# A change to a kernel

A Trainium2 kernel in raw Bass for eight cores. Each change is traced through the code before it is run; then its result is given, and at the end why.

## The inputs

From the reference program:

~~~python
D_MODEL = 1024
BATCH = 16
SEQ = 2048
DEPTH = 2
HEAD_DIM_A = 64
N_HEADS_A = 6
D_A = N_HEADS_A * HEAD_DIM_A
HEAD_DIM_B = 96
N_HEADS_B = 4
D_B = N_HEADS_B * HEAD_DIM_B
POOL_WINDOWS = (2, 4, 8, 16)
N_GROUPS_C = len(POOL_WINDOWS)
GROUP_DIM_C = 64
D_C = N_GROUPS_C * GROUP_DIM_C
D_MIX = D_A + D_B + D_C
D_IN = 2 * D_A + 2 * D_B + D_C
CONV_WIDTH = 31
CHUNK = 128
D_FF = ((8 * D_MODEL // 3 + 255) // 256) * 256
RMS_EPS = 1e-6
LN_EPS = 1e-5
kernel_name = "hybrid_conv_gmlp_pool_block"
def setup_inputs(seed: int = 0) -> dict:
    key = jax.random.key(seed)
    ks = jax.random.split(key, 20)
    n = lambda k, shape, s: jax.random.normal(k, shape, jnp.float32) * s
    L = DEPTH
    return {
        "x": n(ks[0], (BATCH, SEQ, D_MODEL), 1.0),
        "norm1_g": 1.0 + n(ks[1], (L, D_MODEL), 0.02),
        "w_in": n(ks[2], (L, D_MODEL, D_IN), D_MODEL ** -0.5),
        "conv_w": n(ks[3], (L, CONV_WIDTH, D_A), CONV_WIDTH ** -0.5),
        "conv_b": n(ks[4], (L, D_A), 0.01),
        "conv_ln_g": 1.0 + n(ks[5], (L, D_A), 0.02),
        "conv_ln_b": n(ks[6], (L, D_A), 0.01),
        "w_pw": n(ks[7], (L, D_A, D_A), D_A ** -0.5),
        "sg_ln_g": 1.0 + n(ks[8], (L, D_B), 0.02),
        "sg_ln_b": n(ks[9], (L, D_B), 0.01),
        "w_s": n(ks[10], (L, N_HEADS_B, CHUNK, CHUNK), CHUNK ** -0.5),
        "b_s": 1.0 + n(ks[11], (L, N_HEADS_B, CHUNK), 0.02),
        "w_pool": n(ks[12], (L, N_GROUPS_C, GROUP_DIM_C, GROUP_DIM_C), GROUP_DIM_C ** -0.5),
        "pool_scale": 1.0 + n(ks[13], (L, D_C), 0.02),
        "w_out": n(ks[14], (L, D_MIX, D_MODEL), D_MIX ** -0.5),
        "norm2_g": 1.0 + n(ks[15], (L, D_MODEL), 0.02),
        "w_gate_up": n(ks[16], (L, D_MODEL, 2 * D_FF), D_MODEL ** -0.5),
        "w_down": n(ks[17], (L, D_FF, D_MODEL), D_FF ** -0.5),
        "final_g": 1.0 + n(ks[18], (D_MODEL,), 0.02),
    }
~~~

## The kernel

This version passes the check below. Parts that the changes do not touch are left out, as marked.

~~~python
from collections import deque
import numpy as np
import concourse.bass as bass
import concourse.mybir as mybir
from concourse.bass_utils import run_bass_kernel_spmd
F32 = mybir.dt.float32
BF16 = mybir.dt.bfloat16
AF = mybir.ActivationFunctionType
ALU = mybir.AluOpType
D = 1024
S = 2048
NT = 512
NJ = S // NT
DA = 384
DB = 384
# ... lines 16 to 19 left out
ZH = 16
TB = 16
NBLK = S // TB
NI = 8
NG = DA // NI
ND = 3
RMS_EPS = 1e-6
LN_EPS = 1e-5
N_CORES = 8
CHUNKS = [(0, 6), (6, 6), (12, 6), (18, 4)]
NRING = 3
# ... lines 31 to 43 stand in the diff
        self.ops = []
        self.gen = 0
        self.cnt = 0
        self.waited = {}
        self.dma_rr = 0
        self.dma_vals = {}
    @property
    def semkey(self):
        return ("e", self.name, self.gen)
SEM_LIMIT = 30000
N_DMA_SEMS = {"gpsimd": 20, "sync": 24, "scalar": 4}
class Prog:
    def __init__(self):
        self.eng = {n: Eng(n) for n in ("tensor", "vector", "scalar", "gpsimd", "sync")}
# ... lines 58 to 70 stand in the diff
                self.ranged.append(b)
        elif rng is not None:
            assert b.rng == rng, (key, b.rng, rng)
        return b
    def add(self, engname, fn, reads=(), writes=(), dma=False, final=False):
        e = self.eng[engname]
        deps = {}
        def need(tok):
            if tok is None:
                return
            k, v = tok
            if deps.get(k, 0) < v:
                deps[k] = v
        for b in reads:
            need(b.w)
            for o in b.ov:
                need(o.w)
        for b in writes:
            need(b.w)
            for t in b.r.items():
                need(t)
            for o in b.ov:
                need(o.w)
                for t in o.r.items():
                    need(t)
        if dma:
# ... lines 97 to 119 left out
        e.ops.append((fn, waits, tok, dma))
# ... lines 121 to 131 left out
    def emit(self, nc):
        keys = set()
        for e in self.eng.values():
            for fn, waits, tok, dma in e.ops:
# ... lines 136 to 142 left out
        with nc.Block() as block:
            def mk(e):
                def body(eh):
                    for fn, waits, tok, dma in e.ops:
# ... lines 147 to 149 left out
                        ins.then_inc(sems[tok[0]], 16 if dma else 1)
# ... lines 151 to 164 left out
def build_program(nseq=2, depth=2):
    nc = bass.Bass("TRN2", target_bir_lowering=False)
    P = Prog()
    L = depth
    def din(name, shape):
        return nc.dram_tensor(name, list(shape), F32, kind="ExternalInput").ap()
    x_d = din("x", [nseq, S, D])
    w_a_d = din("w_a", [L, 128, 8, 2 * DA])
    w_uv_d = din("w_uv", [L, 128, 8, 2 * DB])
# ... lines 174 to 184 left out
    pv_d = din("pvec", [128, L, NPV])
    final_g_d = din("final_g", [D])
    out_d = nc.dram_tensor("out", [nseq, S, D], F32, kind="ExternalOutput").ap()
    yd = [nc.dram_tensor("yd%d" % i, [S, DA], BF16, kind="Internal").ap() for i in range(2)]
    base = (nc.sbuf_base + 31) // 32 * 32
    top = nc.sbuf_top
    cur = [base]
    B = P.buf
# ... lines 193 to 195 left out
    def alloc(name, shape, dt):
        nb = nbytes(shape, dt)
        off = cur[0]
        cur[0] += nb
        assert cur[0] <= top, (name, cur[0], top)
        return nc.alloc_sbuf_tensor_at(name, list(shape), dt, offset=off)
    identF = alloc("identF", [128, 128], F32)
    identb = alloc("identb", [128, 128], BF16)
    onesb = alloc("onesb", [128, 128], BF16)
    mhalf = alloc("mhalf", [128, 16], F32)
    invcnt = alloc("invcnt", [128, 2, 16], F32)
    invw = alloc("invw", [128, 2], F32)
    M8 = alloc("M8", [128, NI], F32)
    ocS = alloc("ocS", [128, 2], BF16)
    pv = alloc("pv", [128, L, NPV], F32)
    wsT = alloc("wsT", [128, 4, 128], BF16)
    w_pw = alloc("w_pw_sb", [128, 3, DA], BF16)
    wpl = alloc("wpl", [128, 2, 128], BF16)
    dsp = alloc("dsp", [128, 3, 4, 128], BF16)
    sqr = [alloc("sqr%d" % i, [128, NT], BF16) for i in range(2)]
    r1 = alloc("r1", [128, 16], F32)
    r2 = alloc("r2", [128, 16], F32)
    rF = alloc("rF", [128, 16], F32)
    spf = alloc("spf", [128, 8], F32)
# ... lines 220 to 225 stand in the diff
    class AT:
        def __init__(self, name, off, shape, dt):
            self.name = name
            self.off = off
# ... lines 230 to 238 stand in the diff
    w_z = AT("w_z_sb", 12288, [128, 8, DC], BF16)
    w_uv = AT("w_uv_sb", 16384, [128, 8, 2 * DB], BF16)
    wo = AT("wo", 0, [128, 8, D], BF16)
    xb = [AT("xb%d" % j, 28672 + 8192 * j, [128, 8, NT], BF16) for j in range(NJ)]
    h2T = [AT("h2T%d" % j, 28672 + 8192 * j, [128, 8, NT], BF16) for j in range(NJ)]
    ybT = [AT("ybT%d" % j, 28672 + 8192 * j, [128, 3, NT], BF16) for j in range(NJ)]
    yc = [AT("yc%d" % j, 28672 + 8192 * j + 4096, [128, 2, NT], BF16) for j in range(NJ)]
    toep = AT("toep", 61440, [128, NG, ND, NI, TB], BF16)
    xc = AT("xc", 61440, [128, DA, TB], F32)
    ring = [AT("ring%d" % i, 61440 + 8192 * i, [128, 2, 8, 256], BF16) for i in range(NRING)]
    wd = AT("wd", 86016, [128, 6, D], BF16)
# ... lines 250 to 258 stand in the diff
    sig = [AT("sig%d" % i, 116928 + 1536 * i, [128, DA], F32) for i in range(2)]
# ... lines 260 to 266 stand in the diff
    rbc = AT("rbc", 132288, [128, NT], F32)
    cbB = AT("cbB", 132288, [128, DA], F32)
    XSO = [45056, 61440, 77824, 61440]
    xstage = [[AT("xst%d_%d" % (j, q), XSO[j] + 4096 * q, [128, D], F32) for q in range(4)] for j in range(NJ)]
    gFB = AT("gFB", 94208, [128, D], F32)
    osA = [AT("osA%d" % i, 98304 + 4096 * i, [128, D], F32) for i in range(3)]
    osB = [AT("osB%d" % i, 53248 + 4096 * i, [128, D], F32) for i in range(2)]
    osF = [AT("osF%d" % i, 28672 + 4096 * i, [128, D], F32) for i in range(8)]
    banks = [nc.alloc_psum_tensor("bank%d" % i, [128, 512], F32) for i in range(8)]
    bank_rr = [0]
    def next_bank():
        for _ in range(8):
            i = bank_rr[0] % 8
            bank_rr[0] += 1
            b_ = B("bank", i)
            if b_.w is None or len(b_.r) > 0:
                return banks[i], b_
        raise AssertionError("all PSUM banks are held")
    def dma(q, out, in_, reads=(), writes=(), final=False):
        return P.add(q, lambda e, out=out, in_=in_: e.dma_start(out=out, in_=in_), reads=reads, writes=writes,
                     dma=True, final=final)
    def mm(out, pairs, reads, writes, first=True, last=True):
        def fn(e, out=out, pairs=pairs, first=first, last=last):
            n = len(pairs)
            ins = None
            for i, (l, r) in enumerate(pairs):
                ins = e.matmul(out, l, r, start=(first and i == 0), stop=(last and i == n - 1))
            return ins
        return P.add("tensor", fn, reads=reads, writes=writes)
    def mms(groups, reads, writes):
        def fn(e, groups=groups):
            ins = None
            for out, pairs in groups:
                n = len(pairs)
                for i, (l, r) in enumerate(pairs):
                    ins = e.matmul(out, l, r, start=(i == 0), stop=(i == n - 1))
            return ins
        return P.add("tensor", fn, reads=reads, writes=writes)
# ... lines 305 to 311 left out
    def act_op(out, in_, func, reads, writes, scale=None, bias=None):
        def fn(e, out=out, in_=in_, func=func, scale=scale, bias=bias):
            kw = {}
            if scale is not None:
                kw["scale"] = scale
            if bias is not None:
                kw["bias"] = bias
            return e.activation(out=out, in_=in_, func=func, **kw)
        return P.add("scalar", fn, reads=reads, writes=writes)
    def vec(fn, reads, writes):
        return P.add("vector", fn, reads=reads, writes=writes)
    def pool(fn, reads, writes):
        return P.add("gpsimd", fn, reads=reads, writes=writes)
    def tt(out, in0, in1, op, reads, writes, eng="vector"):
        return P.add(eng, lambda e, out=out, in0=in0, in1=in1, op=op: e.tensor_tensor(out=out, in0=in0, in1=in1, op=op),
                     reads=reads, writes=writes)
    def ts(out, in0, s1, s2, op0, op1, reads, writes, eng="vector"):
        def fn(e, out=out, in0=in0, s1=s1, s2=s2, op0=op0, op1=op1):
            if op1 is None:
                return e.tensor_scalar(out=out, in0=in0, scalar1=s1, scalar2=None, op0=op0)
            return e.tensor_scalar(out=out, in0=in0, scalar1=s1, scalar2=s2, op0=op0, op1=op1)
        return P.add(eng, fn, reads=reads, writes=writes)
    def stt(out, in0, scalar, in1, op0, op1, reads, writes):
        return vec(lambda e, out=out, in0=in0, scalar=scalar, in1=in1, op0=op0, op1=op1:
                   e.scalar_tensor_tensor(out=out, in0=in0, scalar=scalar, in1=in1, op0=op0, op1=op1),
                   reads=reads, writes=writes)
    bg = deque()
    lo = deque()
    done = set()
    def push(fn, tag=None, q=None):
        (bg if q is None else q).append((fn, tag))
    def pop(q):
        fn, tag = q.popleft()
        fn()
        if tag is not None:
            done.add(tag)
    def tick(n=1):
        for _ in range(n):
            if bg:
                pop(bg)
            elif lo:
                pop(lo)
    def need(tag):
        while tag not in done:
            pop(bg)
    def need_lo(tag):
        while tag not in done:
            pop(lo)
    def drain():
        while bg:
            pop(bg)
        while lo:
            pop(lo)
    bC = B("consts")
    bPV = B("pv")
    def pvc(l, i):
        return pv[:, l, i:i + 1]
    def bxT(k, j):
        return B("xT", k, j)
    def bxb(j, k):
        return xb[j].b(k, lo=1024 * k, n=1024)
    def bh2(j, k):
        return h2T[j].b(k, lo=1024 * k, n=1024)
    def jc(j):
        return slice(j * NT, (j + 1) * NT)
    def x_dma(s, j):
        for q in range(4):
# ... lines 379 to 393 stand in the diff
        dma("gpsimd", vconv[:].rearrange("p g d t -> p (g d t)"), conv_t_d[l], [], [vconv.b()])
    def wo_b(i):
        return wo.b(i, lo=(0, 6144, 12288)[i], n=(6144, 6144, 4096)[i])
    def load_wo(l, i):
        k0, k1 = (0, 3, 6)[i], (3, 6, 8)[i]
        dma("gpsimd", wo[:, k0:k1, :], w_out_d[l, :, k0:k1, :], [], [wo_b(i)])
    def ring_b(slot, h):
        return ring[slot].b(h, lo=4096 * h, n=4096)
    def load_ring(l, fp, slot):
        for h in range(2):
            dma("gpsimd", ring[slot][:, h], w_gu_d[l, fp, :, h], [], [ring_b(slot, h)])
    def load_wd(l, ci):
        f0, nf = CHUNKS[ci]
        dma("gpsimd", wd[:, 0:nf, :], w_down_d[l, :, f0:f0 + nf, :], [], [wd.b(ci == len(CHUNKS) - 1, n=nf * 2048)])
# ... lines 408 to 414 stand in the diff
    pool(lambda e: e.tensor_copy(out=identb[:], in_=identF[:]), [bC], [bC])
# ... lines 416 to 436 stand in the diff
    def norm_closures(s, l, j, rt, kind, with_xb):
        st = {}
        sqs = {}
        br = B("r", kind, j)
        def sq(k):
            i = sq_rr[0] % len(sqr)
            sq_rr[0] += 1
            sqs[k] = i
            act_op(sqr[i][:], xT[:, k, jc(j)], AF.Square, [bxT(k, j)], [B("sqr", i)])
        def stat(k):
            if k == 0:
                st["bk"], st["bb"] = next_bank()
# ... lines 449 to 456 left out
            P.add("tensor", fn, reads=[B("sqr", i), bC], writes=[bb])
        def mkxb(k):
            if k % 2 == 0:
                ts(xb[j][:, k, :], xT[:, k, jc(j)], pvc(l, PV_G1 + k), None, ALU.mult, None, [bxT(k, j), bPV], [bxb(j, k)])
            else:
                act_op(xb[j][:, k, :], xT[:, k, jc(j)], AF.Copy, [bxT(k, j), bPV], [bxb(j, k)],
                       scale=pvc(l, PV_G1 + k))
        def fin():
            ts(rt[:, 4 * j:4 * j + 4], st["bk"][:, 0:4], RMS_EPS, None, ALU.add, None, [st["bb"]], [br])
            pool(lambda e: e.tensor_tensor(out=rt[:, 4 * j:4 * j + 4], in0=rt[:, 4 * j:4 * j + 4],
                                           in1=mhalf[:, 0:4], op=ALU.pow), [br, bC], [br])
        def step(k):
            if k >= 2:
                stat(k - 2)
            if k < 8:
                if with_xb:
                    mkxb(k)
                sq(k)
        for k in range(9):
            push(lambda k=k: step(k))
        def last():
            stat(7)
            fin()
        push(last, (kind, s, l, j))
    def split_bcast_closures(s, l, j, rt, kind, sink):
        br = B("r", kind, j)
        bs = B("spl")
        bd = B("dsp")
        def split():
            c = slice(4 * j, 4 * j + 4)
            vec(lambda e: e.tensor_copy(out=spb[:, 0, :], in_=rt[:, c]), [br], [bs])
            tt(spf[:, 0:4], rt[:, c], spb[:, 0, :], ALU.subtract, [br, bs], [bs])
# ... lines 489 to 507 stand in the diff
            bk, bb = next_bank()
            transposes([(bk[:, q * 128:(q + 1) * 128], xstage[j][q][:, k * 128:(k + 1) * 128], identF[:])
                        for q in range(4)], [xstage[j][q].b() for q in range(4)] + [bC], [bb])
            if k % 2 == 0:
                act_op(xT[:, k, jc(j)], bk[:], AF.Copy, [bb], [bxT(k, j)])
            else:
                vec(lambda e, bk=bk, k=k: e.tensor_copy(out=xT[:, k, jc(j)], in_=bk[:]), [bb], [bxT(k, j)])
            tick()
    def fin_store(s, j, stages):
        br = B("r", "rF", j)
        for q in range(4):
            tb = j * 4 + q
            os_ = stages[tb % len(stages)]
            for hf in range(2):
                bk, bb = next_bank()
                transposes([(bk[:, kk * 128:(kk + 1) * 128],
                             xT[:, hf * 4 + kk, j * NT + q * 128:j * NT + (q + 1) * 128], identF[:])
                            for kk in range(4)], [bxT(hf * 4 + kk, j) for kk in range(4)] + [bC], [bb])
                stt(os_[:, hf * 512:(hf + 1) * 512], bk[:], rF[:, 4 * j + q:4 * j + q + 1],
                    gFB[:, hf * 512:(hf + 1) * 512], ALU.mult, ALU.mult, [bb, br, gFB.b()],
                    [os_.b(hf, lo=2048 * hf, n=2048)])
# ... lines 529 to 538 stand in the diff
        return xc.b(b, lo=2048 * b, n=2048)
    def A(s, l, j):
        need(("r1", s, l, j))
        yt = ytok[j % 2]
        for q in range(4):
# ... lines 544 to 557 stand in the diff
        ydt = yd[s % 2]
        byd = B("yd", s % 2, j)
        dma("sync", ydt[j * NT:(j + 1) * NT, :].rearrange("(q p) c -> p q c", p=128), yt[:],
            [yt.b(q, lo=768 * q, n=768) for q in range(4)], [byd])
# ... lines 562 to 568 stand in the diff
            for i in range(NI):
                def f(part=part, i=i):
                    o = toep[:, part * gs:(part + 1) * gs, :, i, :]
# ... lines 572 to 580 stand in the diff
            bk, bb = next_bank()
            groups = []
            for gp in range(4):
                g = 4 * b + gp
# ... lines 585 to 591 stand in the diff
            tick()
    def lna_closures(s, l):
        bst = [B("bna", i) for i in range(4)]
        allx = [xc_b(b) for b in range(12)]
        def stats(t):
            tq, ti = t // 4, t % 4
            vec(lambda e: e.bn_stats(out=bna[:, ti, 0:6], in_=xc[:, :, t]), allx, [bst[ti]])
            vec(lambda e: e.bn_aggr(out=bna[:, ti, 8:10], in_=bna[:, ti, 0:6]), [bst[ti]], [bst[ti]])
        def fin():
            ts(bna[:, :, 10], bna[:, :, 9], LN_EPS, None, ALU.add, None, bst, bst)
            pool(lambda e: e.tensor_tensor(out=bna[:, :, 10], in0=bna[:, :, 10], in1=mhalf[:, 0:4], op=ALU.pow),
                 bst + [bC], bst)
        def app(t):
            ti = t % 4
            ts(xc[:, :, t], xc[:, :, t], bna[:, ti, 8:9], bna[:, ti, 10:11], ALU.subtract, ALU.mult,
               [bst[ti]] + allx, [B("xh", t)])
        for tq in range(4):
            for ti in range(4):
                push(lambda t=4 * tq + ti: stats(t), None, lo)
            push(fin, None, lo)
            for ti in range(4):
                push(lambda t=4 * tq + ti: app(t), ("lna", s, l, tq) if ti == 3 else None, lo)
    def lnt(s, l, tq):
        need_lo(("lna", s, l, tq))
        for ct in range(3):
            bk, bb = next_bank()
# ... lines 618 to 629 stand in the diff
            mm(bk[:, 0:DB], [(xb[j][:, k, q * 128:(q + 1) * 128], w_uv[:, k, DB:2 * DB]) for k in range(8)], rd, [bb])
# ... lines 631 to 661 stand in the diff
            mm(bk[:, 0:DB].rearrange("p (q d) -> p q d", q=4), [(wsT[:, h, :], vn[:, :, hc])],
               [vn.b(q, lo=768 * q, n=768) for q in range(4)] + [B("wsT")], [bb])
            stt(ybt[:, :, hc], bk[:, 0:DB].rearrange("p (q d) -> p q d", q=4), pvc(l, PV_BS + h), ug[:, :, hc],
                ALU.add, ALU.mult, [bb, bPV] + [ug.b(q, lo=768 * q, n=768) for q in range(4)], [ybt.b()])
    def TR(s, l, j):
        for cts in ((0, 1), (2,)):
            bk, bb = next_bank()
            bv = bk.bitcast(BF16)
            transposes([(bv[:, (ct - cts[0]) * 512 + q * 128:(ct - cts[0]) * 512 + (q + 1) * 128],
                         ybt[:, q, ct * 128:(ct + 1) * 128], identb[:]) for ct in cts for q in range(4)],
# ... lines 672 to 678 stand in the diff
        split_bcast_closures(s, l, j, r1, "r1", sink)
    def Z(s, l, j):
        need(("r1bc", s, l, j))
        rd = [bxb(j, k) for k in range(8)] + [w_z.b()]
        if j == 0:
            pool(lambda e: e.memset(zc[:, :, 0:ZH], 0.0), [], [zc.b()])
        else:
            act_op(zc[:, :, 0:ZH], zc[:, :, NT:NT + ZH], AF.Copy, [zc.b()], [zc.b()])
        for m in range(2):
# ... lines 688 to 719 stand in the diff
        y = ya[j % 2]
        for n in range(8):
            nc_ = slice(n * 128, (n + 1) * 128)
            bk, bb = next_bank()
            pairs = [(wo[:, i, nc_], y[:, i, :]) for i in range(3)]
            pairs += [(wo[:, 3 + i, nc_], ybT[j][:, i, :]) for i in range(3)]
            pairs += [(wo[:, 6 + i, nc_], yc[j][:, i, :]) for i in range(2)]
            mm(bk[:], pairs, [y.b(), ybT[j].b(), yc[j].b(), wo_b(0), wo_b(1), wo_b(2)], [bb])
            tt(xT[:, n, jc(j)], xT[:, n, jc(j)], bk[:], ALU.add, [bxT(n, j), bb], [bxT(n, j)])
            tick(2)
    def norm2(s, l, j):
        norm_closures(s, l, j, r2, "r2", False)
        hold = {}
        def sink(bk, bb):
            hold["k"] = (bk, bb)
        split_bcast_closures(s, l, j, r2, "r2", sink)
        def sc(k):
            bk, bb = hold["k"]
            stt(h2T[j][:, k, :], xT[:, k, jc(j)], pvc(l, PV_G2 + k), bk[:], ALU.mult, ALU.mult,
                [bxT(k, j), bb, bPV], [bh2(j, k)])
        for k in range(8):
            push(lambda k=k: sc(k), ("h2", s, l, j) if k == 7 else None)
    def act_b(fi, j):
        return act.b(fi, j, lo=4096 * fi + 1024 * j, n=1024)
    def FFN(s, l, after):
        cnt = [0]
        for ci, (f0, nf) in enumerate(CHUNKS):
            last = ci + 1 == len(CHUNKS)
            if ci == 0:
                order = [(fi, j) for j in range(NJ) for fi in range(2)]
# ... lines 750 to 792 left out
            if ci + 1 < len(CHUNKS):
                load_wd(l, ci + 1)
    for s in range(nseq):
        for l in range(L):
            if l == 0:
                def pre(j, s=s):
                    if s > 0:
                        need(("rF", s - 1, L - 1, j))
# ... lines 801 to 804 left out
                    norm_closures(s, 0, j, r1, "r1", True)
# ... lines 806 to 813 left out
                pre(3)
                A(s, l, 2)
            else:
                load_conv(l)
                A(s, l, 0)
                A(s, l, 1)
                A(s, l, 2)
# ... lines 821 to 871 stand in the diff
                WO(s, l, j)
                norm2(s, l, j)
                if j + 2 < NJ:
                    PW(s, l, j + 2)
            nxt = None
            if l + 1 < L:
                nxt = l + 1
            elif s + 1 < nseq:
                nxt = 0
            def after(nxt=nxt):
                if nxt is not None:
                    load_w_a(nxt)
                    load_w_rest(nxt)
            FFN(s, l, after)
    for j in range(NJ):
        need(("rF", nseq - 1, L - 1, j))
        fin_store(nseq - 1, j, osF)
    assert not bg and not lo
# ... lines 890 to 892 left out
def _get_nc(nseq, depth):
    key = (nseq, depth)
    if key not in _NC_CACHE:
        _NC_CACHE[key] = build_program(nseq=nseq, depth=depth)
    return _NC_CACHE[key]
# ... lines 898 to 900 left out
def _layout(inputs):
# ... lines 902 to 911 left out
    ct = np.zeros((l, NI, TB, NG, ND * TB), np.float32)
# ... lines 913 to 951 left out
~~~

## The check

Each version is built for the chip and then run in the instruction-level simulator with its race detector on. The run must end, and the outputs must be finite and agree with the reference within bounds. A version can fail by a data race, a semaphore race, a deadlock, NaN or inf, wrong values, a read of memory that it has not written, or a refusal by the build. The simulator fills memory that was never written with NaN and refuses most reads of bytes that still belong to an earlier tile.

## Change 1, to the kernel above

~~~diff
--- before.py
+++ after.py
@@ -31,13 +31,14 @@
 PV_G1, PV_G2, PV_LNG, PV_LNB, PV_PS, PV_BS = 0, 8, 16, 19, 22, 24
 NPV = 28
 class Buf:
-    __slots__ = ("name", "w", "r", "rng", "ov")
-    def __init__(self, name, rng=None):
+    __slots__ = ("name", "w", "r", "rng", "ov", "grp")
+    def __init__(self, name, rng=None, grp=None):
         self.name = name
         self.w = None
         self.r = {}
         self.rng = rng
         self.ov = []
+        self.grp = grp
 class Eng:
     def __init__(self, name):
         self.name = name
@@ -58,13 +59,15 @@
         self.bufs = {}
         self.ranged = []
         self.final_tokens = []
-    def buf(self, *key, rng=None):
+    def buf(self, *key, rng=None, grp=None):
         b = self.bufs.get(key)
         if b is None:
-            b = Buf(key, rng)
+            b = Buf(key, rng, grp)
             self.bufs[key] = b
             if rng is not None:
                 for o in self.ranged:
+                    if grp is not None and o.grp == grp:
+                        continue
                     if o.rng[0] < rng[1] and rng[0] < o.rng[1]:
                         o.ov.append(b)
                         b.ov.append(o)
@@ -220,6 +223,7 @@
     spb = alloc("spb", [128, 3, 4], BF16)
     bnv = alloc("bnv", [128, 48], F32)
     bna = alloc("bna", [128, 4, 16], F32)
+    pp0 = alloc("pp0", [128, NT], BF16)
     xT = alloc("xT", [128, 8, S], F32)
     AB = cur[0]
     assert AB + 134336 <= top, (AB, top)
@@ -230,9 +234,9 @@
             self.nb = nbytes(shape, dt)
             self.t = nc.alloc_sbuf_tensor_at(name, list(shape), dt, offset=AB + off)
             assert AB + off + self.nb <= top, name
-        def b(self, *tag, lo=0, n=None):
+        def b(self, *tag, lo=0, n=None, grp=None):
             n = self.nb - lo if n is None else n
-            return B(self.name, *tag, rng=(self.off + lo, self.off + lo + n))
+            return B(self.name, *tag, rng=(self.off + lo, self.off + lo + n), grp=grp)
         def __getitem__(self, k):
             return self.t[k]
     w_a = AT("w_a_sb", 0, [128, 8, 2 * DA], BF16)
@@ -250,9 +254,10 @@
     zc = AT("zc", 86016, [128, 2, ZH + NT], F32)
     zF = AT("zF", 90240, [128, ZH + NT], F32)
     zG = AT("zG", 92352, [128, ZH + NT], F32)
-    pp = AT("pp", 94464, [128, 2, NT], BF16)
+    zF0 = AT("zF0", 94464, [128, NT], F32)
+    pp1 = AT("pp1", 96512, [128, NT], BF16)
     y2 = AT("y2", 98304, [128, NBLK + 2, NG], BF16)
-    silT = AT("silT", 98304, [128, 3, S], BF16)
+    silT = AT("silT", 98304, [128, 3, TB, NBLK], BF16)
     act = AT("act", 98304, [128, 6, S], BF16)
     tsil = [AT("tsil%d" % i, 122880 + 2048 * i, [128, NT], F32) for i in range(2)]
     ytok = [AT("ytok%d" % i, 110784 + 3072 * i, [128, 4, DA], BF16) for i in range(2)]
@@ -260,7 +265,7 @@
     vconv = AT("vconv", 120000, [128, NG, ND, TB], BF16)
     ug = AT("ug", 110784, [128, 4, DB], BF16)
     vg = AT("vg", 113856, [128, 4, DB], F32)
-    vn = AT("vn", 120000, [128, 4, DB], BF16)
+    vn2 = [AT("vn%d" % i, (120000, 126144)[i], [128, 4, DB], BF16) for i in range(2)]
     ybt = AT("ybt", 123072, [128, 4, DB], BF16)
     sgB = AT("sgB", 129216, [128, 2, DB], F32)
     ya = [AT("ya%d" % i, 110784 + 3072 * i, [128, 3, NT], BF16) for i in range(2)]
@@ -379,15 +384,16 @@
             tb = 4 * j + q
             dma("sync", xstage[j][q][:], x_d[s, tb * 128:(tb + 1) * 128, :], [], [xstage[j][q].b()])
     def load_w_a(l):
-        dma("gpsimd", w_a[:, :, DA:2 * DA], w_a_d[l, :, :, DA:2 * DA], [], [w_a.b()])
-        dma("gpsimd", w_a[:, :, 0:DA], w_a_d[l, :, :, 0:DA], [], [w_a.b()])
+        dma("gpsimd", w_a[:, :, DA:2 * DA], w_a_d[l, :, :, DA:2 * DA], [], [w_a.b(1, grp="w_a")])
+        dma("gpsimd", w_a[:, :, 0:DA], w_a_d[l, :, :, 0:DA], [], [w_a.b(0, grp="w_a")])
     def load_w_rest(l):
-        dma("gpsimd", w_uv[:, :, DB:2 * DB], w_uv_d[l, :, :, DB:2 * DB], [], [w_uv.b()])
-        dma("gpsimd", w_uv[:, :, 0:DB], w_uv_d[l, :, :, 0:DB], [], [w_uv.b()])
+        dma("gpsimd", w_uv[:, :, DB:2 * DB], w_uv_d[l, :, :, DB:2 * DB], [], [w_uv.b(1, grp="w_uv")])
+        dma("gpsimd", w_uv[:, :, 0:DB], w_uv_d[l, :, :, 0:DB], [], [w_uv.b(0, grp="w_uv")])
         dma("gpsimd", w_z[:], w_z_d[l], [], [w_z.b()])
         dma("gpsimd", w_pw[:], w_pw_d[l], [], [B("w_pw")])
         dma("gpsimd", wpl[:], w_pool_d[l], [], [B("wpl")])
         dma("gpsimd", wsT[:], w_s_d[l], [], [B("wsT")])
+    def mask_ws():
         pool(lambda e: e.affine_select(out=wsT[:], in_=wsT[:], pattern=[[0, 4], [1, 128]], compare_op=ALU.is_ge,
                                        fill=0.0, base=0, channel_multiplier=-1), [B("wsT"), bC], [B("wsT")])
     def load_conv(l):
@@ -408,7 +414,6 @@
     def bwd(ci):
         return wd.b(ci == len(CHUNKS) - 1, n=CHUNKS[ci][1] * 2048)
     x_dma(0, 0)
-    load_w_a(0)
     pool(lambda e: e.memset(identF[:], 1.0), [], [bC])
     pool(lambda e: e.affine_select(out=identF[:], in_=identF[:], pattern=[[-1, 128]], compare_op=ALU.is_equal,
                                    fill=0.0, base=0, channel_multiplier=1), [bC], [bC])
@@ -416,21 +421,23 @@
     pool(lambda e: e.memset(onesb[:], 1.0), [], [bC])
     pool(lambda e: e.memset(mhalf[:], -0.5), [], [bC])
     pool(lambda e: e.memset(ocS[:], 1.0 / 1024.0), [], [bC])
+    load_w_a(0)
+    dma("sync", pv[:], pv_d, [], [bPV])
     x_dma(0, 1)
     x_dma(0, 2)
-    dma("sync", pv[:], pv_d, [], [bPV])
-    pool(lambda e: e.memset(M8[:], 1.0), [], [bC])
+    bC2 = B("consts2")
+    pool(lambda e: e.memset(M8[:], 1.0), [], [bC2])
     pool(lambda e: e.affine_select(out=M8[:], in_=M8[:], pattern=[[-TB, NI]], compare_op=ALU.is_ge,
-                                   fill=0.0, base=0, channel_multiplier=1), [bC], [bC])
+                                   fill=0.0, base=0, channel_multiplier=1), [bC2], [bC2])
     pool(lambda e: e.affine_select(out=M8[:], in_=M8[:], pattern=[[TB, NI]], compare_op=ALU.is_ge,
-                                   fill=0.0, base=TB - 1, channel_multiplier=-1), [bC], [bC])
+                                   fill=0.0, base=TB - 1, channel_multiplier=-1), [bC2], [bC2])
     for m in range(2):
         pool(lambda e, m=m: e.iota(invcnt[:, m, :], [[1, ZH]], base=1, channel_multiplier=0,
-                                   allow_small_or_imprecise_dtypes=True), [], [bC])
+                                   allow_small_or_imprecise_dtypes=True), [], [bC2])
     for m, p0, w in ((0, 0, 2.0), (0, 64, 4.0), (1, 0, 8.0), (1, 64, 16.0)):
-        ts(invcnt[p0:p0 + 64, m, :], invcnt[p0:p0 + 64, m, :], w, None, ALU.min, None, [bC], [bC])
-        vec(lambda e, m=m, p0=p0, w=w: e.memset(invw[p0:p0 + 64, m:m + 1], 1.0 / w), [], [bC])
-    vec(lambda e: e.reciprocal(out=invcnt[:], in_=invcnt[:]), [bC], [bC])
+        ts(invcnt[p0:p0 + 64, m, :], invcnt[p0:p0 + 64, m, :], w, None, ALU.min, None, [bC2], [bC2])
+        vec(lambda e, m=m, p0=p0, w=w: e.memset(invw[p0:p0 + 64, m:m + 1], 1.0 / w), [], [bC2])
+    vec(lambda e: e.reciprocal(out=invcnt[:], in_=invcnt[:]), [bC2], [bC2])
     load_w_rest(0)
     load_conv(0)
     sq_rr = [0]
@@ -489,19 +496,16 @@
             vec(lambda e: e.tensor_copy(out=spb[:, 1, :], in_=spf[:, 0:4]), [bs], [bs])
             tt(spf[:, 4:8], spf[:, 0:4], spb[:, 1, :], ALU.subtract, [bs], [bs])
             vec(lambda e: e.tensor_copy(out=spb[:, 2, :], in_=spf[:, 4:8]), [bs], [bs])
-        def dia(i):
-            for q in range(4):
-                ts(dsp[:, i, q, :], identb[:], spb[:, i, q:q + 1], None, ALU.mult, None, [bs, bC], [bd])
+        def dia():
+            tt(dsp[:].rearrange("p i q t -> p (i q) t"), identb[:].unsqueeze(1).to_broadcast([128, 12, 128]),
+               spb[:].rearrange("p i q -> p (i q)").unsqueeze(2).to_broadcast([128, 12, 128]), ALU.mult,
+               [bs, bC], [bd], eng="gpsimd")
         def bc():
             bk, bb = next_bank()
             mm(bk[:], [(onesb[:], dsp[:, i].rearrange("p q t -> p (q t)")) for i in range(3)], [bd, bC], [bb])
             sink(bk, bb)
         push(split)
-        push(lambda: dia(0))
-        def dia12():
-            dia(1)
-            dia(2)
-        push(dia12)
+        push(dia)
         push(bc, (kind + "bc", s, l, j))
     def x_tr(s, j):
         for k in range(8):
@@ -529,10 +533,10 @@
                 tick()
             dma("sync", out_d[s, tb * 128:(tb + 1) * 128, :], os_[:],
                 [os_.b(0, lo=0, n=2048), os_.b(1, lo=2048, n=2048)], [], final=True)
-    def y2b(u):
+    def y2b(u, i):
         if u < 0:
             return y2.b("h", n=2 * 2 * NG)
-        return y2.b(u, lo=(2 + 32 * u) * NG * 2, n=32 * NG * 2)
+        return y2.b(u, i, lo=(2 + 32 * u) * NG * 2, n=32 * NG * 2, grp="y2")
     def toep_b(b):
         return toep.b(b, lo=3072 * b, n=3072)
     def xc_b(b):
@@ -544,14 +548,16 @@
             tc_ = slice(q * 128, (q + 1) * 128)
             rc = r1[:, 4 * j + q:4 * j + q + 1]
             br = B("r", "r1", j)
-            rd = [bxb(j, k) for k in range(8)] + [w_a.b()]
-            bk, bb = next_bank()
-            mm(bk[:, 0:DA], [(xb[j][:, k, tc_], w_a[:, k, DA:2 * DA]) for k in range(8)], rd, [bb])
+            rd = [bxb(j, k) for k in range(8)]
+            bk, bb = next_bank()
+            mm(bk[:, 0:DA], [(xb[j][:, k, tc_], w_a[:, k, DA:2 * DA]) for k in range(8)],
+               rd + [w_a.b(1, grp="w_a")], [bb])
             sg = sig[q % 2]
             act_op(sg[:], bk[:, 0:DA], AF.Sigmoid, [bb, br], [sg.b()], scale=rc)
             tick()
             bk, bb = next_bank()
-            mm(bk[:, 0:DA], [(xb[j][:, k, tc_], w_a[:, k, 0:DA]) for k in range(8)], rd, [bb])
+            mm(bk[:, 0:DA], [(xb[j][:, k, tc_], w_a[:, k, 0:DA]) for k in range(8)],
+               rd + [w_a.b(0, grp="w_a")], [bb])
             stt(yt[:, q, :], bk[:, 0:DA], rc, sg[:], ALU.mult, ALU.mult, [bb, br, sg.b()],
                 [yt.b(q, lo=768 * q, n=768)])
             tick()
@@ -562,7 +568,7 @@
         src = ydt.rearrange("(b t) (i g) -> i t b g", t=TB, i=NI)
         for i in range(NI):
             dma("sync", y2[TB * i:TB * (i + 1), 2 + 32 * j:2 + 32 * (j + 1), :], src[i, :, 32 * j:32 * (j + 1), :],
-                [byd], [y2b(j)])
+                [byd], [y2b(j, i)])
     def toep_closures():
         gs = NG // 3
         for part in range(3):
@@ -572,9 +578,9 @@
                     v = vconv[:, part * gs:(part + 1) * gs, :, :]
                     wr = [toep_b(b) for b in range(4 * part, 4 * part + 4)]
                     if i % 2 == 0:
-                        ts(o, v, M8[:, i:i + 1], None, ALU.mult, None, [vconv.b(), bC], wr)
+                        ts(o, v, M8[:, i:i + 1], None, ALU.mult, None, [vconv.b(), bC2], wr)
                     else:
-                        act_op(o, v, AF.Copy, [vconv.b(), bC], wr, scale=M8[:, i:i + 1])
+                        act_op(o, v, AF.Copy, [vconv.b(), bC2], wr, scale=M8[:, i:i + 1])
                 push(f, None, lo)
     def conv():
         for b in range(12):
@@ -585,7 +591,7 @@
                 groups.append((bk[:, gp * 128:(gp + 1) * 128],
                                [(y2[:, 2 - d:2 - d + NBLK, g], toep[:, g, d].rearrange("p i t -> p (i t)"))
                                 for d in range(ND)]))
-            mms(groups, [y2b(u) for u in range(-1, NJ)] + [toep_b(b)], [bb])
+            mms(groups, [y2b(-1, 0)] + [y2b(u, i) for u in range(NJ) for i in range(NI)] + [toep_b(b)], [bb])
             tt(xc[:, 32 * b:32 * b + 32, :], bk[:].rearrange("p (c t) -> p c t", t=TB),
                cbB[:, 32 * b:32 * b + 32].unsqueeze(2).to_broadcast([128, 32, TB]),
                ALU.add, [bb, cbB.b()], [xc_b(b)])
@@ -618,12 +624,17 @@
             transposes([(bk[:, ti * 128:(ti + 1) * 128], xc[:, ct * 128:(ct + 1) * 128, 4 * tq + ti], identF[:])
                         for ti in range(4)], [B("xh", 4 * tq + ti) for ti in range(4)] + [xc_b(b) for b in range(12)] + [bC],
                        [bb])
-            dst = silT[:, ct, :].rearrange("p (b t) -> p t b", t=TB)[:, 4 * tq:4 * tq + 4, :]
+            dst = silT[:, ct, 4 * tq:4 * tq + 4, :]
             act_op(dst, bk[:].rearrange("p (t b) -> p t b", t=4), AF.Silu, [bb, bPV],
-                   [silT.b(ct, tq, lo=4096 * ct, n=4096)], scale=pvc(l, PV_LNG + ct), bias=pvc(l, PV_LNB + ct))
+                   [silT.b(ct, tq, lo=4096 * ct + 1024 * tq, n=1024)], scale=pvc(l, PV_LNG + ct), bias=pvc(l, PV_LNB + ct))
             tick()
     def V(s, l, j):
-        rd = [bxb(j, k) for k in range(8)] + [w_uv.b()]
+        def vstat(q):
+            bst = B("bnv")
+            vec(lambda e: e.bn_stats(out=bnv[:, q * 6:q * 6 + 6], in_=vg[:, q, :]),
+                [vg.b(q, lo=1536 * q, n=1536)], [bst])
+            vec(lambda e: e.bn_aggr(out=bnv[:, 24 + 2 * q:26 + 2 * q], in_=bnv[:, q * 6:q * 6 + 6]), [bst], [bst])
+        rd = [bxb(j, k) for k in range(8)] + [w_uv.b(1, grp="w_uv")]
         br = B("r", "r1", j)
         for q in range(4):
             bk, bb = next_bank()
@@ -631,31 +642,38 @@
             act_op(vg[:, q, :], bk[:, 0:DB], AF.Gelu, [bb, br], [vg.b(q, lo=1536 * q, n=1536)],
                    scale=r1[:, 4 * j + q:4 * j + q + 1])
             tick()
+            push(lambda q=q: vstat(q))
+            tick()
         bst = B("bnv")
-        for q in range(4):
-            vec(lambda e, q=q: e.bn_stats(out=bnv[:, q * 6:q * 6 + 6], in_=vg[:, q, :]),
-                [vg.b(q, lo=1536 * q, n=1536)], [bst])
-        for q in range(4):
-            vec(lambda e, q=q: e.bn_aggr(out=bnv[:, 24 + 2 * q:26 + 2 * q], in_=bnv[:, q * 6:q * 6 + 6]), [bst], [bst])
-        mvv = bnv[:, 24:32].rearrange("p (q t) -> p q t", t=2)
-        ts(bnv[:, 32:36], mvv[:, :, 1], LN_EPS, None, ALU.add, None, [bst], [bst])
-        pool(lambda e: e.tensor_tensor(out=bnv[:, 32:36], in0=bnv[:, 32:36], in1=mhalf[:, 0:4], op=ALU.pow),
-             [bst, bC], [bst])
-        for q in range(4):
+        vn = vn2[j % 2]
+        def pw():
+            mvv = bnv[:, 24:32].rearrange("p (q t) -> p q t", t=2)
+            ts(bnv[:, 32:36], mvv[:, :, 1], LN_EPS, None, ALU.add, None, [bst], [bst])
+            pool(lambda e: e.tensor_tensor(out=bnv[:, 32:36], in0=bnv[:, 32:36], in1=mhalf[:, 0:4], op=ALU.pow),
+                 [bst, bC], [bst])
+        def ap1(q):
             stt(vg[:, q, :], vg[:, q, :], bnv[:, 24 + 2 * q:25 + 2 * q], sgB[:, 0, :], ALU.subtract, ALU.mult,
                 [vg.b(q, lo=1536 * q, n=1536), bst, sgB.b()], [vg.b(q, lo=1536 * q, n=1536)])
+        def ap2(q):
             stt(vn[:, q, :], vg[:, q, :], bnv[:, 32 + q:33 + q], sgB[:, 1, :], ALU.mult, ALU.add,
                 [vg.b(q, lo=1536 * q, n=1536), bst, sgB.b()], [vn.b(q, lo=768 * q, n=768)])
+        push(pw)
+        for q in range(4):
+            push(lambda q=q: ap1(q))
+        for q in range(4):
+            push(lambda q=q: ap2(q), ("vn", s, l, j) if q == 3 else None)
     def U(s, l, j):
-        rd = [bxb(j, k) for k in range(8)] + [w_uv.b()]
+        rd = [bxb(j, k) for k in range(8)] + [w_uv.b(0, grp="w_uv")]
         br = B("r", "r1", j)
         for q in range(4):
             bk, bb = next_bank()
             mm(bk[:, 0:DB], [(xb[j][:, k, q * 128:(q + 1) * 128], w_uv[:, k, 0:DB]) for k in range(8)], rd, [bb])
             act_op(ug[:, q, :], bk[:, 0:DB], AF.Gelu, [bb, br], [ug.b(q, lo=768 * q, n=768)],
                    scale=r1[:, 4 * j + q:4 * j + q + 1])
-            tick()
+            tick(2)
     def SP(s, l, j):
+        need(("vn", s, l, j))
+        vn = vn2[j % 2]
         for h in range(4):
             hc = slice(96 * h, 96 * h + 96)
             bk, bb = next_bank()
@@ -672,7 +690,7 @@
                        [ybt.b(), bC], [bb])
             act_op(ybT[j][:, cts[0]:cts[-1] + 1, :].rearrange("p c t -> p (c t)"), bv[:, 0:512 * len(cts)], AF.Copy,
                    [bb], [ybT[j].b()])
-            tick()
+            tick(2)
     def Zprep(s, l, j):
         def sink(bk, bb):
             act_op(rbc[:], bk[:], AF.Copy, [bb], [rbc.b()])
@@ -688,32 +706,52 @@
             bk, bb = next_bank()
             mm(bk[:], [(w_z[:, k, m * 128:(m + 1) * 128], xb[j][:, k, :]) for k in range(8)], rd, [bb])
             tt(zc[:, m, ZH:ZH + NT], bk[:], rbc[:], ALU.mult, [bb, rbc.b()], [zc.b()])
-            tick()
+            tick(2)
         W = ZH + NT
+        z0, z1 = zc[:, 0, :], zc[:, 1, :]
+        def pt(out, i0, i1, rd, wr):
+            tt(out, i0, i1, ALU.add, rd, wr, eng="gpsimd")
+        def m0():
+            pt(zG[:, 1:W], z0[:, 1:W], z0[:, 0:W - 1], [zc.b()], [zG.b()])
+            pt(zF0[64:128, :], zG[64:128, ZH:W], zG[64:128, ZH - 2:W - 2], [zG.b()], [zF0.b()])
+            pt(zF0[0:64, :], z0[0:64, ZH:W], z0[0:64, ZH - 1:W - 1], [zc.b()], [zF0.b()])
+        def m1():
+            pt(zG[:, 1:W], z1[:, 1:W], z1[:, 0:W - 1], [zc.b(), zF0.b()], [zG.b()])
+            pt(zF[:, 3:W], zG[:, 3:W], zG[:, 1:W - 2], [zG.b()], [zF.b()])
+            pt(zG[:, 7:W], zF[:, 7:W], zF[:, 3:W - 4], [zF.b()], [zG.b()])
+            pt(zF[64:128, ZH:W], zG[64:128, ZH:W], zG[64:128, ZH - 8:W - 8], [zG.b()], [zF.b()])
+            pool(lambda e: e.tensor_copy(out=zF[0:64, ZH:W], in_=zG[0:64, ZH:W]), [zG.b()], [zF.b()])
+        def fin(m):
+            f = zF0[:, :] if m == 0 else zF[:, ZH:W]
+            fb = zF0.b() if m == 0 else zF.b()
+            zm = zc[:, m, :]
+            out, ob = (pp0, B("pp0")) if m == 0 else (pp1, pp1.b())
+            stt(out[:], f, invw[:, m:m + 1], zm[:, ZH:W], ALU.mult, ALU.subtract, [fb, zc.b(), bC2], [ob])
+            if j == 0:
+                tt(f[:, 0:ZH], f[:, 0:ZH], invcnt[:, m, :], ALU.mult, [fb, bC2], [fb])
+                tt(out[:, 0:ZH], f[:, 0:ZH], zm[:, ZH:2 * ZH], ALU.subtract, [fb, zc.b()], [ob])
+        m0()
+        m1()
+        for i in range(4):
+            push(lambda: None)
+        push(lambda: fin(0))
+        for i in range(4):
+            push(lambda: None)
+        push(lambda: fin(1), ("pp", s, l, j))
+    def PM(s, l, j):
+        need(("pp", s, l, j))
         for m in range(2):
-            zm = zc[:, m, :]
-            tt(zG[:, 1:W], zm[:, 1:W], zm[:, 0:W - 1], ALU.add, [zc.b()], [zG.b()], eng="gpsimd")
-            tt(zF[:, 3:W], zG[:, 3:W], zG[:, 1:W - 2], ALU.add, [zG.b()], [zF.b()], eng="gpsimd")
-            if m == 1:
-                tt(zG[:, 7:W], zF[:, 7:W], zF[:, 3:W - 4], ALU.add, [zF.b()], [zG.b()], eng="gpsimd")
-                tt(zF[:, 15:W], zG[:, 15:W], zG[:, 7:W - 8], ALU.add, [zG.b()], [zF.b()], eng="gpsimd")
-            act_op(zF[0:64, ZH:W], zG[0:64, ZH:W], AF.Copy, [zG.b()], [zF.b()])
-            stt(pp[:, m, :], zF[:, ZH:W], invw[:, m:m + 1], zm[:, ZH:W], ALU.mult, ALU.subtract,
-                [zF.b(), zc.b(), bC], [pp.b()])
-            if j == 0:
-                tt(zF[:, ZH:2 * ZH], zF[:, ZH:2 * ZH], invcnt[:, m, :], ALU.mult, [zF.b(), bC], [zF.b()])
-                tt(pp[:, m, 0:ZH], zF[:, ZH:2 * ZH], zm[:, ZH:2 * ZH], ALU.subtract, [zF.b(), zc.b()], [pp.b()])
-    def PM(s, l, j):
-        for m in range(2):
-            bk, bb = next_bank()
-            mm(bk[:], [(wpl[:, m, :], pp[:, m, :])], [pp.b(), B("wpl")], [bb])
+            bk, bb = next_bank()
+            mm(bk[:], [(wpl[:, m, :], (pp0 if m == 0 else pp1)[:])], [B("pp0") if m == 0 else pp1.b(), B("wpl")], [bb])
             act_op(yc[j][:, m, :], bk[:], AF.Identity, [bb, bPV], [yc[j].b()], scale=pvc(l, PV_PS + m))
     def PW(s, l, j):
         y = ya[j % 2]
         for co in range(3):
             bk, bb = next_bank()
-            mm(bk[:], [(w_pw[:, ci, co * 128:(co + 1) * 128], silT[:, ci, jc(j)]) for ci in range(3)],
-               [silT.b(ci, tq, lo=4096 * ci, n=4096) for ci in range(3) for tq in range(4)] + [B("w_pw")], [bb])
+            mm(bk[:].rearrange("p (b t) -> p b t", t=TB),
+               [(w_pw[:, ci, co * 128:(co + 1) * 128],
+                 silT[:, ci, :, 32 * j:32 * (j + 1)].rearrange("p t b -> p b t")) for ci in range(3)],
+               [silT.b(ci, tq, lo=4096 * ci + 1024 * tq, n=1024) for ci in range(3) for tq in range(4)] + [B("w_pw")], [bb])
             act_op(y[:, co, :], bk[:], AF.Copy, [bb], [y.b()])
             tick()
     def WO(s, l, j):
@@ -821,51 +859,37 @@
             dma("sync", sgB[:, 0, :], sg_ln_g_d[l].partition_broadcast(128), [], [sgB.b()])
             dma("sync", sgB[:, 1, :], sg_ln_b_d[l].partition_broadcast(128), [], [sgB.b()])
             dma("sync", cbB[:], conv_b_d[l].partition_broadcast(128), [], [cbB.b()])
-            pool(lambda e: e.memset(y2[:, 0:2, :], 0.0), [], [y2b(-1)])
+            pool(lambda e: e.memset(y2[:, 0:2, :], 0.0), [], [y2b(-1, 0)])
             need(("r1", s, l, 3))
             toep_closures()
             A(s, l, 3)
             drain()
+            mask_ws()
+            V(s, l, 0)
+            U(s, l, 0)
             load_wo(l, 0)
             load_wo(l, 1)
-            V(s, l, 0)
-            U(s, l, 0)
+            Zprep(s, l, 0)
             conv()
             lna_closures(s, l)
-            Zprep(s, l, 0)
-            SP(s, l, 0)
-            V(s, l, 1)
-            Z(s, l, 0)
-            Zprep(s, l, 1)
-            TR(s, l, 0)
-            U(s, l, 1)
-            PM(s, l, 0)
-            SP(s, l, 1)
-            V(s, l, 2)
-            Z(s, l, 1)
-            Zprep(s, l, 2)
-            TR(s, l, 1)
-            U(s, l, 2)
-            PM(s, l, 1)
-            SP(s, l, 2)
-            V(s, l, 3)
-            Z(s, l, 2)
-            Zprep(s, l, 3)
-            TR(s, l, 2)
-            U(s, l, 3)
-            PM(s, l, 2)
-            SP(s, l, 3)
-            lnt(s, l, 0)
-            Z(s, l, 3)
-            load_wo(l, 2)
-            TR(s, l, 3)
-            lnt(s, l, 1)
-            lnt(s, l, 2)
-            lnt(s, l, 3)
+            for j in range(NJ):
+                Z(s, l, j)
+                if j + 1 < NJ:
+                    Zprep(s, l, j + 1)
+                    need(("vn", s, l, j))
+                    V(s, l, j + 1)
+                SP(s, l, j)
+                TR(s, l, j)
+                if j + 1 < NJ:
+                    U(s, l, j + 1)
+                else:
+                    for tq in range(4):
+                        lnt(s, l, tq)
+                    load_wo(l, 2)
+                PM(s, l, j)
             for fp in range(NRING):
                 load_ring(l, fp, fp)
             PW(s, l, 0)
-            PM(s, l, 3)
             load_wd(l, 0)
             PW(s, l, 1)
             for j in range(NJ):
~~~

### Trace

1. Hunks, in the diff's order.
 - `Buf`/`Prog.buf`: `grp`; buffers of one group get no overlap edge.
 - `pp0`: 1024 B per partition, outside the arena.
 - `AT.b`: passes `grp`.
 - Arena: `pp` becomes `zF0` (94464) and `pp1` (96512); `silT` is reshaped; `vn` becomes `vn2` at 120000 and 126144.
 - Loads: `w_a`, `w_uv` get per-half buffers; `mask_ws` is split out.
 - Start: `load_w_a(0)` and `pv` move; `bC2` covers `M8`, `invcnt`, `invw`.
 - `dia`: one GpSimd `tensor_tensor`.
 - `y2b(u, i)`: grouped, one per `i`. `A`, `toep_closures` and `conv` follow the new names.
 - `lnt`/`PW`: new `silT` layout.
 - `V`: statistics and application are pushed to `bg`. `U`, `TR`, `Z`: `tick(2)`. `SP`: `need("vn")`.
 - `Z`: pooling on GpSimd, `fin` deferred. `PM`: `need("pp")`.
 - Main loop: reordered; `Zprep(s, l, 0)` now stands before `conv()`.

2. Does `grp` drop a needed edge? The two `w_a` buffers cover the same bytes range, but the DMAs write columns `DA:2*DA` and `0:DA`, which are disjoint, and each matmul names its own half. `wo` has no group, so it still overlaps both. For `y2`, the eight `i` write partitions `TB*i` to `TB*(i+1)`, disjoint. `conv` lists all 4 x 8 buffers plus `y2b(-1, 0)`. Closed by that list.

3. Space. The fixed tensors, rounded to 32 B each: 512+256+256+64+128+32+32+32+224 = 1536; `wsT` 1024, `w_pw` 2304, `wpl` 512, `dsp` 3072, `sqr` 2048 give 10496; r1, r2, rF, `spf`, `spb`, `bnv`, `bna` add 704 for 11200; `pp0` makes 12224; `xT` 65536 makes 77760. With 134336 the end is 212096 above the base. The Trainium skill's usable size is about 208 KiB, 212992 B, so 896 B remain for the base. The value of `nc.sbuf_base` and the body of `nbytes` are not printed; nothing printed shows an overflow.

4. Arena ranges. `zG` ends at 92352+2112 = 94464, `zF0` at 96512, `pp1` at 97536, below `y2` at 98304. `vn2[0]` ends at 123072 where `ybt` starts; `ybt` ends at 126144 where `vn2[1]` starts, which ends at 129216, the start of `sgB`. `tsil` overlaps `vn2[1]`, and the ranges carry the edge.

5. Constants. `M8`, `invcnt`, `invw` are written under `bC2` and read under `bC2` in `toep_closures` and `fin`. `identb`, `onesb`, `mhalf`, `ocS` stay under `bC`. `mask_ws` runs once per layer and each layer has one `load_w_rest`, so the mask precedes `SP`, which reads `B("wsT")`.

6. `dia`: output is 12 x 128 bf16, inputs are `identb` and `spb` broadcast with step 0, all in SBUF, which GpSimd can reach. One nonzero product per row, exact. Reads `bs`, `bC`, writes `bd`; `bc` reads `bd`.

7. `silT`: 16 x 128 bf16 is 4096 B per `ct`; `4*tq` rows of 256 B start at 1024*`tq`, matching `lo`. `PW` reads `[128, 32, 16]` into a bank seen as (b t) with t = 16, so token 16b+t lands at its place.

8. `Z` pooling. `zF0[0:64]` is window 2, `zF0[64:128]` sums two window-2 values two apart, window 4. In `m1`, `zG` from 7 is window 8 and `zF[64:128, ZH:W]` adds `zG` 8 back, starting at column 8, already written. The copy to `zF[0:64]` gives window 8. Lowest reads are `zG` column 1 and `zF` column 3, both written. `fin` is forced by `PM(j)` before `Z(j+1)` rewrites `zc`.

9. `V` closures: is `vg` rewritten before `ap2`? `need(("vn", s, l, j))` precedes `V(s, l, j + 1)`, so ap2 of j is issued first, and the buffers order the engines. `TR(j)` writes `ybT[j]` over `xb[j]` after `V(j)`, `U(j)`, `Z(j)` have been issued. `load_wo(l, 2)` overwrites `w_z` after `Z(3)`. These hold.

10. The moved `Zprep(s, l, 0)`. Its sink is `act_op(rbc[:], bk[:], AF.Copy, [bb], [rbc.b()])`. `rbc` lies at 132288 for 2048 B; `cbB = AT("cbB", 132288, [128, DA], F32)` lies at 132288 for 1536 B. All of `cbB` is under `rbc`. `conv` reads `cbB[:, 32 * b:32 * b + 32]` in each of 12 trips. Can the sink run between trips? `conv` ends each trip with `tick()`, which pops `bg` first.

11. Queue count. `drain()` leaves `bg` and `lo` empty. In `V(0)` each q pushes `vstat` and the next tick pops it: 0 left. Then `pw`, four `ap1`, four `ap2` make 9. `U(0)` does 4 x `tick(2)` = 8 pops, leaving `ap2(3)`. `load_wo` pushes nothing. `Zprep(0)` pushes `split`, `dia`, `bc`. So `bg` is `ap2(3)`, `split`, `dia`, `bc`.

12. `conv` by hand. b=0: `tt` reads `cbB` 0 to 31, tick pops `ap2(3)`. b=1: pops `split`. b=2: pops `dia`. b=3: `tt` reads 96 to 127, tick pops `bc`, which issues the matmul and the write of `rbc`. b=4: `tt` reads `cbB` 128 to 159, now rbc values. b=5 to b=11 read likewise, up to column 383. `cbB` is loaded once per layer, before `toep_closures`, so nothing restores it.

13. Is it a race? `rbc.b()` and `cbB.b()` overlap without a group, so the write of `rbc` waits for the reads of b=0..3 and the `tt` of b=4 takes `need(o.w)` on that write. The accesses are ordered: the data are simply wrong, and finite, since rbc has been fully written.

14. Size. `rbc` is the broadcast reciprocal rms, near 1 in the first layer, where `conv_b` is about 0.01. Channels 0 to 127 get the right bias and 128 to 383 get about 1 extra. The layer norm across channels removes a common shift but not this step; with a 1/3 to 2/3 split it adds variance near 0.22 to an output of order one or below. Every token of every sequence is affected. The former order, `conv()` then `Zprep`, kept the sink out of the loop.

15. Weighing. The certain fault is the overwritten `cbB`, fixed by issue order and met in the first layer. It gives no unordered access, no unwritten byte and no cycle, since every dependency points back in program order. The base of SBUF is the only printed doubt about the build. The forecast is finite outputs that miss the reference.

Verdict before the run: it gives wrong values (chance of passing: 4 in 100).

### Result

The version read memory that it had not written, or went out of bounds.

~~~text
RuntimeError: Attempt to read data for sbuf tensor cbB_117 (id: 80) accessed memory that's potentially conflicting with
  - rbc_116 (line 235, 
~~~

## Trying a fix

Step 12 found it: `bc`, popped by the tick of b=3, makes `rbc` (`rbc_116`) the owner of bytes that the b=4 read of `cbB` (`cbB_117`) still needs. The simulator refuses that read instead of passing wrong values. The line set early by the change is `Zprep(s, l, 0)`.

~~~diff
--- before.py
+++ after.py
@@ -870,7 +870,7 @@
             load_wo(l, 0)
             load_wo(l, 1)
-            Zprep(s, l, 0)
             conv()
             lna_closures(s, l)
+            Zprep(s, l, 0)
             for j in range(NJ):
                 Z(s, l, j)
~~~

All 12 reads of `cbB` are now issued before `bc` enters `bg`, and `Z(s, l, 0)` still forces it by `need(("r1bc", s, l, j))`. The ticks of `conv` pop only `ap2(3)`, as `lo` is empty until `lna_closures`. No space is added. What remains is a second fault behind the first, in the deferred `V` and `fin` closures or the grouped buffers; recounting their ranges and order shows none. Chance of passing: 88 in 100.

The patched version passed the check.

The run confirms that the order `conv()`, `lna_closures(s, l)`, `Zprep(s, l, 0)` passes the whole check; the patched version was not run on a chip. The patch cures the fault and does not merely quiet the check. It gives up one part of the change, the broadcast closures of `Zprep(s, l, 0)` popped inside `conv`. The other hunks passed together; none was tested alone.

## Why change 1 failed

The deciding rule comes from the stated check: the simulator refuses most reads of bytes that another tile holds, even where the accesses are ordered. Before the change, `conv()` stood before `Zprep(s, l, 0)`, so the sink could not be queued until the last `cbB` read was issued. A chip would be harmed, by the code: the overlap edge orders the b=4 read after the write, so reciprocal rms values would be added as conv bias to channels 128 to 383 (not run).

The trace in hindsight. Steps 10 to 12 reached the cause, with the closure count and the trip. The forecast failed at step 13, "the data are simply wrong, and finite", and at step 15, which chose wrong values. They assumed that the simulator would return `rbc`'s bytes through the name `cbB`. It keeps account of which tensor holds the bytes, and `AT` gives the two separate `alloc_sbuf_tensor_at` tensors at one offset, so the run stopped before any output was compared. Step 14's size estimate describes a chip, not this run.

Step 2 closed the two `w_a` halves as disjoint columns of one byte range, which holds. Step 3 could give the end only relative to `nc.sbuf_base`; the run got past the build, so space was not the fault. Step 4 walked arena ranges but skipped the `rbc`/`cbB` pair; step 10 caught it. The pass of the patched version bears out steps 10 to 12.

To carry over. When deferred work moves ahead of a loop that pops the queue, count pops to find which trip issues each write, and check it against aliased tensors the loop still reads. In this simulator an ordered read of bytes overwritten through another tensor's name is in most cases a refused read, not wrong values.
